# A change to a kernel

A Trainium2 kernel in raw Bass. Each change is traced through the code before it is run; then its result is given, and at the end why.

## The inputs

From the reference program:

~~~python
D_MODEL = 2048
BATCH = 1
SEQ = 256
DEPTH = 2
CHUNK = 64
N_META = 16
N_MIXERS = 2
N_MLA = (DEPTH + N_MIXERS - 1) // N_MIXERS
N_LRU = DEPTH // N_MIXERS
MLA_HEADS = 16
Q_LORA = 512
KV_LORA = 512
QK_NOPE = 128
QK_ROPE = 64
V_HEAD = 128
ROPE_THETA = 10000.0
Q_BLOCK = 128
D_RNN = D_MODEL
RNN_BLOCKS = 16
RNN_BW = D_RNN // RNN_BLOCKS
CONV_W = 4
LRU_C = 8.0
D_FF = -(-8 * D_MODEL // (3 * 256)) * 256
RMS_EPS = 1e-6
NEG_BIG = -1e30
HEAD_DIM = 64
HALF_DIM = HEAD_DIM // 2
N_MIXERS_2 = 4
N_HEADS_PER_MIXER = 8
MIX_WIDTH = N_MIXERS_2 * N_HEADS_PER_MIXER * HEAD_DIM
IN_COLS = 4 * MIX_WIDTH + N_HEADS_PER_MIXER
N_QK_NORMED = 3
DILATED_SEGMENTS = ((128, 1), (512, 4), (2048, 16))
MOBA_BLOCK = 256
MOBA_TOPK = 3
MOBA_Q_CHUNK = 64
NEG = -1e30
SCALE = HEAD_DIM ** -0.5
_drawn_inputs = setup_inputs
def setup_inputs(seed=0):
    out = dict(first_inputs(seed))
    for name, value in second_inputs(seed + 1).items():
        if name != "x":
            out[name + "_2"] = value
    return out
def setup_inputs(seed=0):
    import zlib
    import numpy as np
    out = dict(_drawn_inputs(seed))
    spreads = {}
    factors = {'norm_mix': 4.079,
     'mla_q_norm': 8.0,
     'mla_kv_norm': 8.0,
     'lru_b_gate_a': 8.0,
     'lru_b_gate_x': 8.0,
     'norm_gain_2': 4.891,
     'q_norm_gain_2': 8.0,
     'k_norm_gain_2': 8.0}
    for name, (base, spread) in spreads.items():
        noise = np.random.default_rng([zlib.crc32(name.encode()), seed]).standard_normal(out[name].shape)
        drawn = base * np.exp(spread * noise) if base else spread * noise
        out[name] = __import__('jax').numpy.asarray(drawn.astype(out[name].dtype))
    for name, factor in factors.items():
        out[name] = (out[name] * factor).astype(out[name].dtype)
    return out
~~~

## The kernel

This version passes the check below. Parts that the changes do not touch are left out, as marked.

~~~python
from contextlib import ExitStack
import concourse.bass as bass
import numpy as np
from concourse import mybir
F32 = mybir.dt.float32
F32R = mybir.dt.float32r
ALU = mybir.AluOpType
ACT = mybir.ActivationFunctionType
X = mybir.AxisListType.X
P = 128
D = 2048
KD = D // P
META = 16
SEQ = 256
T = META + SEQ
# ... lines 16 to 25 left out
VH = 128
# ... lines 27 to 32 left out
HD = 64
# ... lines 34 to 94 left out
def build(nc, xT, vecs, tables, wf, mla_w_in, mla_w_uq, mla_w_ukv, mla_w_o, lru_w_in, lru_y_gates,
          lru_w_o, ffn_w_gu, ffn_w_down, w_in_2, w_out_2, outT):
    VC, NV = vector_columns()
    TC, NT = table_columns()
    with ExitStack() as ctx:
        sems = {}
        def sem(name):
            sems[name] = ctx.enter_context(nc.semaphore(name))
            return sems[name]
        def sb(name, shape, dt=F32, stack=ctx):
            return stack.enter_context(nc.sbuf_tensor(name, shape, dt))
        h = sb("h", [P, KD, T])
        x_hi = sb("x_hi", [P, KD, T], F32R)
        x_lo = sb("x_lo", [P, KD, T], F32R)
# ... lines 109 to 111 left out
        tab = sb("tab", [P, NT])
        vec = sb("vec", [P, NV])
        sq = sb("sq", [P, 2, 2, T])
        acc = sb("acc", [P, 2, T])
# ... lines 116 to 143 left out
        with ExitStack() as s:
            yb = sb("yb", [P, KD, SEQ], F32, s)
            xb = sb("xb", [P, 4, T + CONV - 1], F32, s)
            xc = sb("xc", [P, 4, T], F32, s)
# ... lines 148 to 150 left out
            li = sb("li", [P, 4, T], F32, s)
            la = sb("la", [P, 4, T], F32, s)
            lb = sb("lb", [P, 4, T], F32, s)
            lt = sb("lt", [P, 4, T], F32, s)
            lvec = sb("lvec", [P, 6, KD], F32, s)
        with ExitStack() as s:
# ... lines 157 to 162 left out
            t2 = sb("t2", [P, 4, SEQ], F32, s)
            v2 = sb("v2", [P, 2, SEQ], F32, s)
            s2 = sb("s2", [P, 4, 384], F32, s)
            p2 = sb("p2", [P, 4, 384], F32, s)
# ... lines 167 to 172 stand in the diff
            a, b = TC[name]
            return tab[rows, a:b]
        def vc(name, i=0, n=1):
            if isinstance(i, int):
# ... lines 177 to 187 left out
        slot_done = sem("slot_done")
        pair_free = [sem("pair0_free"), sem("pair1_free")]
# ... lines 190 to 194 left out
        sq_made = sem("sq_made")
        acc_made = sem("acc_made")
# ... lines 197 to 242 left out
        sig_made = sem("sig_made")
        abt_made = sem("abt_made")
        arg_made = sem("arg_made")
# ... lines 246 to 249 left out
        wf_ready = sem("wf_ready")
        f_made = sem("f_made")
        fT_made = sem("fT_made")
        f_turned = sem("f_turned")
# ... lines 254 to 259 stand in the diff
        ss2_made = sem("ss2_made")
        ln2_made = sem("ln2_made")
        rstd2_made = sem("rstd2_made")
        y2_made = sem("y2_made")
        rot2_made = sem("rot2_made")
# ... lines 265 to 286 left out
        def after(place, turns, slots=4, blocks=1):
# ... lines 288 to 293 left out
        LRU = after(FFN[0], 2 * (FT + 4))
        LRT = 2
        LWO = after(LRU, 4, 4 * LRT, LRT)
# ... lines 297 to 315 left out
        N_FFN1 = N_MIX1.next(KD, scaled=False)
# ... lines 317 to 325 left out
        def cols(w, k0, kn, col, n=256):
            v = w.rearrange("(k p) n -> p k n", p=P)[:, k0:k0 + kn, :]
            return v[:, :, col:col + n] if isinstance(col, int) else v[:, :, bass.ds(col, n)]
# ... lines 329 to 332 left out
        W8 = 8 * 256
# ... lines 334 to 337 left out
        def _(sp):
            def load(n, rn, src, kn, width, first=False):
                if not first:
                    sp.wait_ge(lo_made, n - RAW + 1 + 4 * rn)
                sp.dma_start(slot_view(raw, n % RAW, kn, width), src).then_inc(landed[n % RAW], 16)
# ... lines 343 to 346 left out
            def tokens_in(i):
                sp.dma_start(h[:, 4 * i:4 * i + 4, :], xv[:, 4 * i:4 * i + 4, :]).then_inc(x_in[i], 16)
            tokens_in(0)
            sp.dma_start(vec[:], vecs).then_inc(vecs_in, 16)
            sp.dma_start(slot_view(raw, 0, 8, 256)[:, 0:4, :], cols(mla_w_in, 0, 4, 0)).then_inc(first_in, 16)
            sp.dma_start(slot_view(raw, 0, 8, 256)[:, 4:8, :], cols(mla_w_in, 4, 4, 0)).then_inc(landed[0], 16)
            tokens_in(1)
            load(1, 0, cols(mla_w_in, 0, 8, 256), 8, 256, True)
            tokens_in(2)
            load(2, 0, cols(mla_w_in, 8, 8, 0), 8, 256, True)
            tokens_in(3)
            load(3, 0, cols(mla_w_in, 8, 8, 256), 8, 256, True)
            sp.dma_start(tab[:], tables).then_inc(tables_in, 16)
            latents(1)
            load(8, 0, cols(mla_w_in, 0, KD, Q_LORA + KV_LORA - ROPE, P), KD, P)
            with sp.Fori(0, HEADS // 2) as r:
# ... lines 363 to 370 stand in the diff
                for half in range(2):
                    with sp.Fori(0, FT) as r:
                        for i in range(4):
                            load(up_place(f, half).n + i, r,
                                 cols(ffn_w_gu[f], 8 * (i // 2), 8, FF * (i % 2) + FH * half + 256 * r), 8, 256)
                    with sp.Fori(0, 4) as r:
                        for i in range(4):
                            load(down_place(f, half).n + i, r,
                                 cols(ffn_w_down[f], KH * half + 11 * (i // 2), 11, 512 * r + 256 * (i % 2)), 11, 256)
            square(WO, mla_w_o)
            ffn(0)
            with sp.Fori(0, 4) as r:
                for part in range(2):
                    for i in range(4 - 2 * part):
                        load(LRU.n + 4 * part + i, LRT * r,
                             cols(lru_w_in, 8 * (i // 2), 8, D * part + 512 * r + 256 * (i % 2)), 8, 256)
# ... lines 387 to 393 stand in the diff
            sp.wait_ge(slot_done, B2.n)
            sp.dma_start(wf_raw[:].rearrange("p a b -> p (a b)"), wf).then_inc(wf_in, 16)
            with sp.Fori(0, 2) as layer:
                with sp.Fori(0, UNITS) as u:
                    for part in range(2):
                        for i in range(4):
                            src = w2[:, bass.ds(KD * layer + 8 * (i // 2), 8),
                                     bass.ds(MIX * (2 * part + i % 2) + 256 * u, 256)]
                            load(B2.n + 4 * part + i, 2 * u + LT * layer, src, 8, 256)
                with sp.Fori(0, 4) as r:
# ... lines 404 to 407 left out
            sp.wait_ge(pair_free[0], end.p[0])
            sp.wait_ge(pair_free[1], end.p[1])
            sp.dma_start(outT.rearrange("(k p) t -> p k t", p=P), h[:, :, META:T]).then_inc(out_done, 16)
            sp.wait_ge(out_done, 16)
        @block.tensor
        def _(pe):
            def use_slot(n, rn, kn, width, k0, a_hi, a_lo, outs, first, last, moving_weights=False, at_chunk=None,
                         more=None):
                if n != IN.n:
                    pe.wait_ge(lo_made, n + 1 + 4 * rn)
                hi, lo = slot_view(w_hi, n % 2, kn, width), slot_view(w_lo, n % 2, kn, width)
                for k in range(kn):
                    if n == IN.n and k % 4 == 0:
                        pe.wait_ge((first_lo, lo_made)[k // 4], 1)
                    if at_chunk is not None:
                        at_chunk(k0 + k)
                    for out, c in outs:
                        for i, (w, a) in enumerate(((hi, a_hi), (hi, a_lo), (lo, a_hi))):
                            if moving_weights:
                                l, r = a[:, k0 + k, c], w[:, k, :]
                            else:
                                l, r = w[:, k, c], a[:, k0 + k, :]
                            mm = pe.matmul(out, l, r, start=first and k == 0 and i == 0,
                                           stop=last and k == kn - 1 and i == 2)
                if more:
                    mm = more()
                mm.then_inc(slot_done, 1)
            def bank(b, n=T, rows=slice(0, P)):
                return ps[rows, b, 0:n]
            def pair_wait(x, count):
                if not isinstance(count, int) or count > 0:
                    pe.wait_ge(pair_free[x], count)
            def turn(place, rn, rp, kn, a_hi, a_lo, tokens, at_chunk=None, behind=None, values=False,
                     more=None):
                for i in range(4):
                    x, last = i % 2, i >= 2
                    if not last:
                        pair_wait(x, place.p[x] + rp)
                    moving = values and x == 0
                    use_slot(place.n + i, rn, kn, 256, kn * last, a_hi, a_lo,
                             [(bank(2 * x + m, 256 if moving else tokens), slice(P * m, P * m + P)) for m in range(2)],
                             not last, last, moving, at_chunk if x == 0 else None, (more or {}).get(i))
                    if behind and i in behind:
                        behind[i]()
            def turns(place, count, kn, a_hi, a_lo, tokens, at_chunk=None, behind=None, add=0):
                turn(place, add, add, kn, a_hi, a_lo, tokens, at_chunk, behind)
                with pe.Fori(1, count) as r:
                    turn(place, r + add, r + add, kn, a_hi, a_lo, tokens)
            def sum_squares(nm, blocks, tokens, b=4, sym=0):
                pe.wait_ge(acc_made, nm.a0 + blocks + 1 + 9 * sym)
                for i in range(2):
                    mm = pe.matmul(bank(b, tokens), ones[:], acc[:, i, 0:tokens], start=i == 0, stop=i == 1)
                mm.then_inc(ss_made, 1)
            def normed(nm, sym=0):
                def at_chunk(k):
# ... lines 463 to 479 left out
            def project(hs, r):
# ... lines 481 to 490 left out
                for k in range(4):
                    for i, (w, a) in enumerate(passes):
                        mm = pe.matmul(bank(2), w[:, k, 0:P], a[:, k, :], start=k == 0 and i == 0, stop=k == 3 and i == 2)
# ... lines 494 to 496 left out
                for k in range(4):
                    for i, (w, a) in enumerate(passes):
                        mm = pe.matmul(bank(3), w[:, k, P:2 * P], a[:, k, :], start=k == 0 and i == 0, stop=k == 3 and i == 2)
                mm.then_inc(slot_done, 1)
            def turn_values(hs, r):
                pe.wait_ge(vt_out, hs + 1 + 2 * r)
                for tt in range(3):
                    tn = min(P, T - P * tt)
                    mm = pe.transpose(ps[0:tn, 3, VH * tt:VH * tt + VH], vT[:, P * tt:P * tt + tn], tb("ident"))
                mm.then_inc(v_turned, 1)
            def scores(hs, r):
# ... lines 508 to 512 left out
                for i, (q0, _, keys) in enumerate(QT):
                    out = (ps[:, 4, 0:128], ps[:, 4, 128:384], ps[:, 5, 0:T])[i]
                    pe.matmul(out, qn[:, u, q0:q0 + P], kn[:, u, 0:keys], start=True, stop=False)
                    mm = pe.matmul(out, qr[:, q0:q0 + P], kr[:, 0:keys], start=False, stop=True)
                mm.then_inc(ms_made, 1)
            def turn_probs(hs, r):
# ... lines 519 to 521 left out
                for i, (q0, row, keys) in enumerate(QT):
                    a, b = QV[i]
                    rows = slice(row, row + b - a)
                    base = (0, 128, 384)[i]
                    for kt in range(-(-keys // P)):
                        n = min(P, keys - P * kt)
                        out = (ps[0:n, 6, a:b], ps[0:n, 6, T + a - 80:T + b - 80], ps[0:n, 7, 384:448])[kt]
                        mm = pe.transpose(out, ms[rows, base + P * kt:base + P * kt + n],
                                          tab[rows, idn + row:idn + row + b - a])
                mm.then_inc(mpt_made, 1)
            def values(hs, r):
                u = hs % 2
                pe.wait_ge(mpt_out, hs + 1 + 2 * r)
                pe.wait_ge(pair_free[1], HEAD.p[1] + hs + 1 + 2 * r)
# ... lines 536 to 558 left out
            def ffn(f, nm, tokens):
                for half in range(2):
# ... lines 561 to 563 left out
                    def hidden(k):
                        pe.wait_ge(hid_ready, FT * (2 * f + half) + k // 2 + 1)
                    turns(down_place(f, half), 4, 11, hid_hi[:, :, 0:tokens], hid_lo[:, :, 0:tokens], tokens, hidden)
            ffn(0, N_FFN0, T)
            def lru_turn(r, at_chunk=None):
                turn(LRU, LRT * r, LRT * r, 8, xh, xl, T, at_chunk,
                     {1: lambda: sum_squares(N_MIX1, 8, T)} if at_chunk else None)
                def gates(x):
                    n = LRU.n + 6 + x
                    if x or not isinstance(r, int):
                        pe.wait_ge(sig_made, 2 * x + 4 * r)
                    for c in range(2):
                        pe.wait_ge(xc_ready, 2 * x + c + 1 + 4 * r)
                        for g in range(2):
                            at = slice(W8 + P * (2 * c + g), W8 + P * (2 * c + g + 1))
                            hi, lo = w_hi[:, n % 2, at], w_lo[:, n % 2, at]
                            for i, (w, a) in enumerate(((hi, xc_hi), (hi, xc_lo), (lo, xc_hi))):
                                mm = pe.matmul(bank(4 + 2 * c + g), w, a[:, 2 * x + c, :], start=i == 0, stop=i == 2)
                    return mm
                turn(after(LRU, 1), LRT * r, LRT * r, 8, x_hi[:, :, META:T], x_lo[:, :, META:T], SEQ,
                     more={2: lambda: gates(0), 3: lambda: gates(1)})
            lru_turn(0, normed(N_MIX1))
            with pe.Fori(1, 4) as r:
                lru_turn(r)
            def split_pairs(count):
                def at_chunk(k):
# ... lines 590 to 596 stand in the diff
            with pe.Fori(0, 2) as layer:
                def scores2(u):
# ... lines 599 to 604 stand in the diff
                        rows = slice(64 * (hd % 2), 64 * (hd % 2) + 64)
                        q, k = qk[rows, hd // 2, :], qk[rows, 2 + hd // 2, :]
                        if m == 1:
                            pe.matmul(ps[:, 4 + hd, 0:256], k[:, 0:P], q, start=True, stop=True)
                            mm = pe.matmul(ps[:, 4 + hd, 256:384], k[:, P:256], q[:, P:256], start=True, stop=True)
                            continue
                        low, high = ps[:, 4 + hd, 0:128], ps[:, 4 + hd, 128:384]
# ... lines 612 to 626 stand in the diff
                        pe.wait_ge(sp_made, before(u, STICK) + 1 + 2 * layer)
                        for hd in range(4):
                            w = p2[:, hd, :]
                            pe.matmul(ps[:, 4 + hd, 0:256], tb("after"), w[:, 0:256], start=True, stop=False)
                            pe.matmul(ps[:, 4 + hd, 128:256], tb("ones"), w[:, 256:384], start=False, stop=True)
                            mm = pe.matmul(ps[:, 4 + hd, 256:384], tb("after"), w[:, 256:384], start=True, stop=True)
                        mm.then_inc(after_made, 1)
                    else:
                        pe.wait_ge(p_made, 2 * (before(u, NORMED) + 1 + PER_LAYER[NORMED] * layer))
                        for hd in range(4):
                            for a in (0, 128, 256):
                                mm = pe.transpose(ps[:, 4 + hd, a:a + P], s2[:, hd, a:a + P], tb("ident"))
                        mm.then_inc(pt_made, 1)
                def values2(u):
                    pe.wait_ge(pt_ready, 2 * (u + 1 + UNITS * layer))
                    for hd in range(4):
# ... lines 643 to 646 left out
                        mm = pe.matmul(out[:, P:256], v2[:, 1, vh], p2[:, hd, 256:384], start=False, stop=True)
                    mm.then_inc(o_made, 1)
                def head_squares(u):
                    if unit_kind(u)[1]:
                        pe.wait_ge(sq2_made, before(u, NORMED) + 1 + PER_LAYER[NORMED] * layer)
                        for x in range(2):
                            mm = pe.matmul(ps[:, 5 + x, :], tb("pairs"),
                                           t1[:, 2 * x:2 * x + 2, :].rearrange("p a t -> p (a t)"), start=True, stop=True)
                        mm.then_inc(ss2_made, 1)
                def rotate(u):
                    if unit_kind(u)[2]:
                        pe.wait_ge(y2_made, before(u, ROTATED) + 1 + PER_LAYER[ROTATED] * layer)
                        for x in range(2):
                            mm = pe.matmul(ps[:, 6 + x, :], tb("swap"),
                                           qk[:, 2 * x:2 * x + 2, :].rearrange("p a t -> p (a t)"), start=True, stop=True)
                        mm.then_inc(rot2_made, 1)
                rl = LT * layer
                sum_squares(N_B2, 8, SEQ, sym=layer)
                for u in range(UNITS):
                    place = after(B2, 2 * u)
                    turn(place, rl, rl, 8, xh2, xl2, SEQ, normed(N_B2, layer) if u == 0 else None)
                    if u == 0:
# ... lines 669 to 671 left out
                        for k in range(1, KD):
                            pe.matmul(ps[0:8, 7, 0:SEQ], wf_hl[:, k, 0:8], xl2[:, k, :], start=False, stop=False)
                            mm = pe.matmul(ps[0:16, 7, 0:SEQ], wf_hl[:, k, :], xh2[:, k, :], start=False, stop=k == KD - 1)
                        mm.then_inc(f_made, 1)
                    else:
                        turn_probs2(u - 1)
                    def turn_forget():
                        pe.wait_ge(fT_made, 1 + layer)
                        for tt in range(2):
                            for part in range(2):
                                mm = pe.matmul(ps[:, 4, 8 * tt:8 * tt + 8], fT[:, P * tt:P * tt + P],
                                               tab[0:16, TC["ident"][0] + 8 * part:TC["ident"][0] + 8 * part + 8],
                                               start=part == 0, stop=part == 1)
                        mm.then_inc(f_turned, 1)
                    def sum_forget():
                        pe.wait_ge(f_ready, 1 + layer)
                        pe.matmul(ps[:, 4, 16:24], tb("upto8"), lf[:, 2, 0:8], start=True, stop=True)
# ... lines 689 to 694 stand in the diff
                        else:
                            turn_forget()
                        head_squares(u)
                    behind = {0: behind_first, 2: lambda u=u: rotate(u)}
                    if u == 0:
                        behind[1] = sum_forget
                    turn(after(place, 1), rl, rl, 8, xh2, xl2, SEQ, behind=behind, values=True)
# ... lines 702 to 711 left out
        def _(act):
            def hi(n, rn, width):
                act.wait_ge(landed[n % RAW], 16 * (n // RAW + 1) + 16 * rn)
                if n >= 2:
                    act.wait_ge(slot_done, n - 1 + 4 * rn)
                act.activation(w_hi[:, n % 2, 0:width], raw[:, n % RAW, 0:width], ACT.Copy).then_inc(hi_made, 1)
            def square(nm, src, b, tokens, sym=0):
                if b >= 2:
                    act.wait_ge(acc_made, nm.a0 + b + 9 * sym)
                act.activation(sq[:, b % 2, :, 0:tokens], src, ACT.Square).then_inc(sq_made, 1)
# ... lines 722 to 732 left out
            def split(src, blocks, tokens):
                for b in blocks:
                    act.activation(x_hi[:, 2 * b:2 * b + 2, 0:tokens], src[:, 2 * b:2 * b + 2, :], ACT.Copy).then_inc(sp_hi, 1)
# ... lines 736 to 738 left out
            def turn(place, rn, width, read_out, tail, before_last=None):
                hi(place.n + 2, rn, width)
                if before_last:
                    before_last()
                hi(place.n + 3, rn, width)
                if tail:
                    hi(place.n + 4, rn, tail)
                read_out(0)
                if tail:
                    hi(place.n + 5, rn, tail)
                read_out(1)
            def nothing(x):
                pass
            def turns(place, count, width, read_out=lambda r: nothing, tail=None, add=0, begin=0):
                with act.Fori(begin, count - 1) as r:
                    turn(place, r + add, width, read_out(r), width)
                turn(place, count - 1 + add, width, read_out(count - 1), tail)
            def squares_of(place, nm, tokens, add=0, sym=0):
                def of(r):
                    def one(x):
                        act.wait_ge(pair_free[x], place.p[x] + 1 + r + add)
                        act.activation(sq[:, x, :, 0:tokens], h[:, bass.ds(4 * r + 2 * x, 2), T - tokens:T],
                                       ACT.Square).then_inc(sq_made, 1)
                    return one
# ... lines 763 to 863 left out
            def into_norm(place, width, nm, gain, tokens, begin=0):
                squares = squares_of(place, nm, tokens)
                with act.Fori(begin, 3) as r:
                    turn(place, r, width, squares(r), width)
                hi(place.n + 2, 3, width)
                hi(place.n + 3, 3, width)
                scaled_upper(nm, range(8), gain, tokens)
                hi(place.n + 4, 3, W8)
                squares(3)(0)
                hi(place.n + 5, 3, W8)
                scaled_upper(nm, range(8, 12), gain, tokens)
                squares(3)(1)
                scaled_upper(nm, range(12, 16), gain, tokens)
            def ffn_gain(f):
                return lambda c: vc("norm_ffn", KD * f + c)
# ... lines 879 to 917 left out
            def gate_functions(r, chunks):
# ... lines 919 to 924 left out
                e.then_inc(abt_made, 1)
            def roots(r):
                act.wait_ge(arg_made, r + 1)
                act.activation(lb[:], lb[:], ACT.Sqrt).then_inc(root_made, 1)
            def gelu(r):
                for x in range(2):
                    act.wait_ge(pair_free[x], LRU.p[x] + 2 + LRT * r)
                y = yb[:, bass.ds(4 * r, 4), :]
                act.activation(y, y, ACT.Gelu_apprx_tanh).then_inc(gelu_made, 1)
            def lru_turn(r, first, before_tail=None):
                rn = LRT * r
                def conv_out(x):
                    for c in (2 * x, 2 * x + 1):
                        act.wait_ge(conv_step, 16 * r + 8 * x + 6 + c % 2 + 1)
                        act.activation(xc_hi[:, c, :], xc[:, c, :], ACT.Copy).then_inc(xch_made, 1)
                def sigmoids(x):
                    act.wait_ge(slot_done, LRU.n + 4 + x + 3 + 4 * rn)
                    for c in (2 * x, 2 * x + 1):
# ... lines 943 to 945 left out
                        s.then_inc(sig_made, 1)
# ... lines 947 to 965 left out
                if before_tail:
                    act.wait_ge(slot_done, LRU.n + 8 + 4 * rn)
# ... lines 968 to 974 left out
            with act.Fori(1, 3) as r:
                lru_turn(r, False)
            def finished_chunks(blocks):
# ... lines 978 to 998 stand in the diff
            for b in range(8):
                act.wait_ge(xn_made, N_FIN.x0 + 2 * b + 2)
                square(N_B2, hv[:, 2 * b:2 * b + 2, :], b, SEQ)
            act.wait_ge(wf_in, 16)
            with act.Fori(0, 2) as layer:
# ... lines 1004 to 1007 left out
                upper(N_B2, KD, x_hi, SEQ, layer)
# ... lines 1009 to 1030 left out
                for u in range(UNITS):
# ... lines 1032 to 1034 left out
                    def queries_keys(x):
                        act.wait_ge(slot_done, n + x + 3 + 4 * rl)
# ... lines 1037 to 1040 left out
                        c.then_inc(pair_free[x], 1)
                        if is_normed and x == 1:
                            act.wait_ge(pair_free[1], B2.p[1] + 2 * u + 1 + rl)
# ... lines 1044 to 1048 left out
                    def head_rsqrt():
                        if u == 0:
                            act.wait_ge(f_chain, 3 + 3 * layer)
                            act.activation(lf[:, 1, :], lf[:, 1, :], ACT.Exp, scale=-1.0).then_inc(f_act, 1)
# ... lines 1053 to 1086 left out
        def _(dve):
            def lo(n, rn, width):
                dve.wait_ge(hi_made, n + 1 + 4 * rn)
                dve.tensor_tensor(w_lo[:, n % 2, 0:width], raw[:, n % RAW, 0:width],
                                  w_hi[:, n % 2, 0:width].bitcast(F32), ALU.subtract).then_inc(lo_made, 1)
# ... lines 1092 to 1116 left out
            def split(src, blocks, tokens, count):
                for b in blocks:
                    dve.wait_ge(sp_hi, count + b + 1)
                    dve.tensor_tensor(x_lo[:, 2 * b:2 * b + 2, 0:tokens], src[:, 2 * b:2 * b + 2, :],
                                      x_hi[:, 2 * b:2 * b + 2, 0:tokens].bitcast(F32), ALU.subtract).then_inc(sp_ready, 1)
# ... lines 1122 to 1124 left out
            def turn(place, rn, width, read_out, tail):
                lo(place.n + 2, rn, width)
                lo(place.n + 3, rn, width)
                if tail:
                    lo(place.n + 4, rn, tail)
                read_out(0)
                if tail:
                    lo(place.n + 5, rn, tail)
                read_out(1)
            def turns(place, count, width, read_out, tail=None, begin=0):
                with dve.Fori(begin, count - 1) as r:
                    turn(place, r, width, read_out(r), width)
                turn(place, count - 1, width, read_out(count - 1), tail)
            def add_residual(place, tokens, nm=None, add=0, sym=0):
                def of(r):
                    def one(x):
                        dve.wait_ge(slot_done, place.n + x + 3 + 4 * (r + add))
                        hv = h[:, bass.ds(4 * r + 2 * x, 2), T - tokens:T]
                        dve.tensor_tensor(hv, ps[:, 2 * x:2 * x + 2, 0:tokens], hv, ALU.add).then_inc(pair_free[x], 1)
                        if nm is not None and not (isinstance(r, int) and r == 0 and x == 0):
                            b = 2 * r + x - 1
                            dve.wait_ge(sq_made, b + (nm.sq0 + 1) + 8 * sym)
                            dve.wait_ge(acc_made, b + (nm.a0 + 1) + 9 * sym)
                            dve.tensor_tensor(acc[:, :, 0:tokens], acc[:, :, 0:tokens],
                                              sq[:, 1 - x, :, 0:tokens], ALU.add).then_inc(acc_made, 1)
                    return one
                return of
            def rest_of_residual(place, width, tokens, nm, tail, begin=1, add=0, sym=0):
                ro = add_residual(place, tokens, nm, add, sym)
                for r in range(begin, 1):
                    turn(place, r + add, width, ro(r), width)
                with dve.Fori(1, 3) as r:
                    turn(place, r + add, width, ro(r), width)
                turn(place, 3 + add, width, ro(3), tail)
                accumulate(nm, 7, tokens, sym)
            def into_norm(place, width, nm, gain, tokens, begin=0):
                ro = add_residual(place, tokens, nm)
                def scaled_lower(chunks):
                    for c in chunks:
                        dve.wait_ge(xhi_made, nm.hi0 + c + 1)
                        dve.scalar_tensor_tensor(x_lo[:, c, 0:tokens], h[:, c, T - tokens:T], gain(c),
# ... lines 1166 to 1172 stand in the diff
                scaled_lower(range(8))
                lo(place.n + 4, 3, W8)
                ro(3)(0)
                lo(place.n + 5, 3, W8)
                ro(3)(1)
                scaled_lower(range(8, 12))
                accumulate(nm, 7, tokens)
                scaled_lower(range(12, 16))
            def rms(tokens):
                return rstd[:, 0:tokens].unsqueeze(1).broadcast_to([P, 2, tokens])
# ... lines 1183 to 1211 left out
            dve.tensor_scalar(eps_r[:], ps[:, 6, 0:T], EPS / D, EPS * EPS, ALU.mult, ALU.add).then_inc(eps_r_made, 1)
# ... lines 1213 to 1218 left out
            def latent_mean(nm, b):
                dve.wait_ge(ss_made, nm.n0 + 1)
                dve.scalar_tensor_tensor(mean_eps[:], ps[:, b, 0:T], 1.0 / Q_LORA, eps_r[:],
                                         ALU.mult, ALU.add).then_inc(eps_added, 1)
# ... lines 1223 to 1296 left out
            def ffn_gain(f):
                return lambda c: vc("norm_ffn", KD * f + c)
            into_norm(WO, W8, N_FFN0, ffn_gain(0), T, 1)
            def ffn(f, nm, tokens, next_norm, next_gain):
                for half in range(2):
                    place = up_place(f, half)
                    base = FT * (2 * f + half)
                    def read_out(r):
                        def one(x):
                            if x == 0:
                                dve.wait_ge(slot_done, place.n + 3 + 4 * r)
                                dve.wait_ge(rstd_made, nm.n0)
                                dve.tensor_tensor(sil[:, :, 0:tokens], ps[:, 0:2, 0:tokens], rms(tokens),
                                                  ALU.mult).then_inc(pair_free[0], 1)
                                return
                            dve.wait_ge(slot_done, place.n + 4 + 4 * r)
                            dve.tensor_tensor(gated[:, :, 0:tokens], ps[:, 2:4, 0:tokens], rms(tokens),
                                              ALU.mult).then_inc(pair_free[1], 1)
                            dve.wait_ge(pair_free[1], place.p[1] + 1 + r)
# ... lines 1316 to 1336 left out
            def factors():
# ... lines 1338 to 1343 left out
                e, s, s_s, sp = (lvec[:, i, :] for i in (1, 2, 4, 5))
                link(dve.tensor_scalar(s, e, 2.0, None, ALU.add))
# ... lines 1346 to 1349 left out
                link(dve.memset(sp, 1.0 / (2 * terms + 1)))
                for i in range(terms - 1, -1, -1):
                    link(dve.tensor_tensor(sp, sp, s_s, ALU.mult))
                    link(dve.tensor_scalar(sp, sp, 1.0 / (2 * i + 1), None, ALU.add))
                link(dve.scalar_tensor_tensor(sp, sp, 2.0, s, ALU.mult, ALU.mult))
                link(dve.tensor_scalar(s, lam, -1.0, 0.0, ALU.mult, ALU.max))
                link(dve.tensor_tensor(sp, sp, s, ALU.add))
# ... lines 1357 to 1366 stand in the diff
                dve.wait_ge(scan_step, 1 + 5 * r)
                for c in range(4):
                    dve.tensor_tensor_scan(xc[:, c, :], la[:, c, :], lb[:, c, :], 0.0,
                                           ALU.mult, ALU.add).then_inc(scan_step, 1)
                dve.wait_ge(gelu_made, 1 + r)
                for i in range(2):
                    dve.wait_ge(scan_step, 1 + 2 * i + 2 + 5 * r)
                    two = yb[:, bass.ds(4 * r + 2 * i, 2), :]
                    dve.tensor_tensor(two, two, xc[:, 2 * i:2 * i + 2, META:T], ALU.mult).then_inc(lru_out, 1)
            def lru_turn(r, first, before_tail=None):
                rn = LRT * r
                def x_half(x):
                    dve.wait_ge(slot_done, LRU.n + x + 3 + 4 * rn)
                    if first:
                        dve.wait_ge(rstd_made, N_MIX1.n0)
                    dve.tensor_tensor(xb[:, 2 * x:2 * x + 2, CONV - 1:], ps[:, 2 * x:2 * x + 2, 0:T], rms(T),
                                      ALU.mult).then_inc(pair_free[x], 1)
                def conv(x):
                    dve.wait_ge(pair_free[x], LRU.p[x] + 1 + rn)
# ... lines 1386 to 1422 left out
                for x in range(2):
# ... lines 1424 to 1426 left out
                    dve.wait_ge(slot_done, LRU.n + 4 + x + 3 + 4 * rn)
                    dve.tensor_tensor(yb[:, bass.ds(4 * r + 2 * x, 2), :], ps[:, 2 * x:2 * x + 2, 0:SEQ], rms(T)[:, :, META:T],
                                      ALU.mult).then_inc(pair_free[x], 1)
                if before_tail:
                    before_tail((4, 5))
            lru_turn(0, True)
            with dve.Fori(1, 3) as r:
# ... lines 1434 to 1450 stand in the diff
                    clear(N_B2)
                if c % 2 and c > 1:
                    accumulate(N_B2, c // 2 - 1, SEQ)
# ... lines 1454 to 1459 stand in the diff
                norm(N_B2, h[:, :, META:T], KD, lambda c: vc("norm_2", KD * layer + c), x_hi, x_lo, SEQ, layer)
                dve.wait_ge(wfhi_made, 1 + layer)
                dve.tensor_tensor(wf_hl[:, :, 8:16], chunk_at(wf_raw, layer).rearrange("p (a b) -> p a b", b=8),
                                  wf_hl[:, :, 0:8].bitcast(F32), ALU.subtract).then_inc(wf_ready, 1)
                clear(N_B2, layer + 1)
                S4 = ps[:, 4:8, 0:384]
                def masked_scores(u):
# ... lines 1467 to 1475 left out
                    dve.scalar_tensor_tensor(s2[:], S4, SCALE2, mask, ALU.mult, ALU.add).then_inc(s_masked, 1)
                    dve.wait_ge(s_masked, 1 + nd)
                    if unit_kind(u)[0] == 3:
                        fd = u % 2 + 2 * layer
                        dve.wait_ge(cq_made, 1 + layer)
                        for tt, (a, b) in enumerate(((0, 128), (128, 384))):
                            c = cq[:, tt, 4 * (u % 2):4 * (u % 2) + 4].unsqueeze(2).broadcast_to([P, 4, b - a])
                            dve.tensor_tensor(s2[:, :, a:b], s2[:, :, a:b], c, ALU.add).then_inc(cum_added, 1)
# ... lines 1484 to 1486 left out
                def probabilities(u):
                    if unit_kind(u)[0] == 1:
# ... lines 1489 to 1491 left out
                        dve.scalar_tensor_tensor(p2[:], s2[:], 0.0, p2[:], ALU.max, ALU.add).then_inc(stick_chain, 1)
# ... lines 1493 to 1503 left out
                def turned(u):
                    if unit_kind(u)[0] == 1:
# ... lines 1506 to 1509 left out
                        for i in range(2):
                            half = tb("stick").unsqueeze(1).broadcast_to([P, 2, 384])
# ... lines 1512 to 1516 left out
                def gated_result(u):
                    dve.wait_ge(o_made, u + 1 + UNITS * layer)
                    dve.wait_ge(pair_free[1], B2.p[1] + 2 * u + 2 + rl)
                    dve.tensor_tensor(yT[:, 2 * u:2 * u + 2, :], ps[:, 4, :].rearrange("p (a t) -> p a t", a=2),
                                      g2[:], ALU.mult).then_inc(y_made, 1)
                for u in range(UNITS):
# ... lines 1523 to 1542 left out
                    else:
                        dve.wait_ge(f_turned, 1 + layer)
                        bias = vec[:, bass.ds(VC["fb2"] + 8 * layer, 8)].unsqueeze(1).broadcast_to([P, 2, 8])
                        dve.tensor_tensor(lf[:, 0, :].rearrange("p (a b) -> p a b", a=2),
                                          ps[:, 4, 0:16].rearrange("p (a b) -> p a b", a=2), bias, ALU.add).then_inc(f_chain, 1)
                        dve.wait_ge(f_chain, 1 + 3 * layer)
                        dve.scalar_tensor_tensor(lf[:, 1, :], lf[:, 0, :], -1.0, lf[:, 0, :],
                                                 ALU.mult, ALU.max).then_inc(f_chain, 1)
# ... lines 1551 to 1556 stand in the diff
                        gi = (0, 0, 1, 2)[m] + 3 * layer
                        for x, gain in enumerate(("qg2", "kg2")):
                            y = dve.scalar_tensor_tensor(qk[:, 2 * x:2 * x + 2, :], qk[:, 2 * x:2 * x + 2, :], vc(gain, gi),
                                                         t2[:, 2 * x:2 * x + 2, :], ALU.mult, ALU.mult)
                        y.then_inc(y2_made if rotated else qk_made, 1)
                    if u == 0:
# ... lines 1563 to 1568 stand in the diff
                        dve.wait_ge(y2_made, 1 + rd)
                        dve.tensor_tensor(t1[:], qk[:], cos4, ALU.mult).then_inc(t2_made, 1)
                    lo(n + 7, rl, W8)
                    lo(n + 8, rl, W8)
                    if rotated:
# ... lines 1574 to 1577 left out
                        dve.tensor_tensor(qk[:], t1[:], t2[:], ALU.add).then_inc(qk_made, 1)
# ... lines 1579 to 1630 left out
~~~

## The check

Each version is built for the chip and then run in the instruction-level simulator with its race detector on. The run must end, and the outputs must be finite and agree with the reference within bounds. A version can fail by a data race, a semaphore race, a deadlock, NaN or inf, wrong values, a read of memory that it has not written, or a refusal by the build. The simulator fills memory that was never written with NaN and refuses most reads of bytes that still belong to an earlier tile.

## Change 1, to the kernel above

~~~diff
--- before.py
+++ after.py
@@ -167,6 +167,8 @@
             g2 = sb("g2", [P, 2, SEQ], F32, s)
             st2 = sb("st2", [P, 3, 8], F32, s)
             lf = sb("lf", [P, 3, 16], F32, s)
+            lf_wide = sb("lf_wide", [P, 2, P], F32, s)
+            cum_rows = sb("cum_rows", [P, SEQ], F32, s)
             cq = sb("cq", [P, 2, 8], F32, s)
         ps = ctx.enter_context(nc.psum_tensor("ps", [P, 8, 512], F32))
         def tb(name, rows=slice(0, P)):
@@ -254,6 +256,9 @@
         f_chain = sem("f_chain")
         f_act = sem("f_act")
         f_ready = sem("f_ready")
+        wide_cleared = sem("wide_cleared")
+        rows_summed = sem("rows_summed")
+        rows_made = sem("rows_made")
         cq_summed = sem("cq_summed")
         cq_made = sem("cq_made")
         sq2_made = sem("sq2_made")
@@ -363,8 +368,8 @@
                 for i in range(2):
                     load(HEAD.n + 2 * i, r, cols(mla_w_uq, 0, 4, (2 * r + i) * QK, QK), 4, QK)
                     load(HEAD.n + 2 * i + 1, r, cols(mla_w_ukv, 0, 4, (2 * r + i) * 256, 256), 4, 256)
-            def square(place, w):
-                with sp.Fori(0, 4) as r:
+            def square(place, w, begin=0):
+                with sp.Fori(begin, 4) as r:
                     for i in range(4):
                         load(place.n + i, r, cols(w, 8 * (i // 2), 8, 512 * r + 256 * (i % 2)), 8, 256)
             def ffn(f):
@@ -387,7 +392,10 @@
                 for x in range(2):
                     load(LRU.n + 6 + x, LRT * r,
                          lru_y_gates[:, bass.ds(2 * r + x, 1), :], 1, WG)
-            square(LWO, lru_w_o)
+            for half in range(2):
+                for i in range(4):
+                    load(LWO.n + 4 * half + i, 0, cols(lru_w_o, 8 * half, 8, 256 * i), 8, 256)
+            square(LWO, lru_w_o, 2)
             ffn(1)
             w2 = w_in_2.rearrange("l d n -> (l d) n").rearrange("(k p) n -> p k n", p=P)
             wo2 = w_out_2.rearrange("l d n -> (l d) n").rearrange("(k p) n -> p k n", p=P)
@@ -590,7 +598,19 @@
                     if k % 2 == 0:
                         pe.wait_ge(sp_ready, count + k // 2 + 1)
                 return at_chunk
-            turns(LWO, 4, 8, x_hi[:, :, 0:SEQ], x_lo[:, :, 0:SEQ], SEQ, split_pairs(0))
+            scan_hi, scan_lo = x_hi[:, :, 0:SEQ], x_lo[:, :, 0:SEQ]
+            for half in range(2):
+                for i in range(4):
+                    if half == 0:
+                        if i < 2:
+                            pair_wait(i, LWO.p[i])
+                        else:
+                            pe.wait_ge(sig_made, 16)
+                    use_slot(LWO.n + 4 * half + i, 0, 8, 256, 8 * half, scan_hi, scan_lo,
+                             [(bank(2 * i + m, SEQ), slice(P * m, P * m + P)) for m in range(2)],
+                             half == 0, half == 1, at_chunk=split_pairs(0) if i == 0 else None)
+            with pe.Fori(2, 4) as r:
+                turn(LWO, r, r, 8, scan_hi, scan_lo, SEQ)
             ffn(1, N_FFN1, SEQ)
             sum_squares(N_FIN, 8, SEQ)
             xh2, xl2 = x_hi[:, :, 0:SEQ], x_lo[:, :, 0:SEQ]
@@ -599,6 +619,8 @@
                     m, is_normed, _ = unit_kind(u)
                     if is_normed:
                         pe.wait_ge(qk_made, before(u, NORMED) + 1 + PER_LAYER[NORMED] * layer)
+                    if m == 3:
+                        pe.wait_ge(rows_made, 1 + layer)
                     if u > 0:
                         pe.wait_ge(y_made, u + UNITS * layer)
                     for hd in range(4):
@@ -612,15 +634,12 @@
                         forget = m == 3
                         mm = pe.matmul(low, q[:, 0:P], k[:, 0:P], start=True, stop=not forget)
                         if forget:
-                            def of(tt):
-                                i = 8 * tt + 4 * (u % 2) + hd
-                                return lf[:, 2, i:i + 1].broadcast_to([P, P])
-                            pe.matmul(low, of(0), tb("upto8"), start=False, stop=True)
+                            i = TC["ident"][0] + rows.start + 4 * (u % 2) + hd
+                            select = tab[rows, i:i + 1].broadcast_to([HD, P])
+                            pe.matmul(low, select, cum_rows[rows, 0:P], start=False, stop=True)
                         mm = pe.matmul(high, q[:, P:256], k, start=True, stop=not forget)
                         if forget:
-                            pe.matmul(high[:, 0:P], of(0), tb("upto8"), start=False, stop=False)
-                            pe.matmul(high[:, P:256], of(0), tb("ones8"), start=False, stop=False)
-                            mm = pe.matmul(high[:, P:256], of(1), tb("upto8"), start=False, stop=True)
+                            mm = pe.matmul(high, select, cum_rows[rows, :], start=False, stop=True)
                     mm.then_inc(s_made, 1)
                 def turn_probs2(u):
                     if unit_kind(u)[0] == 1:
@@ -689,6 +708,10 @@
                         pe.matmul(ps[:, 4, 24:32], tb("ones8"), lf[:, 2, 0:8], start=True, stop=False)
                         pe.matmul(ps[:, 4, 24:32], tb("upto8"), lf[:, 2, 8:16], start=False,
                                   stop=True).then_inc(cq_summed, 1)
+                        pe.matmul(ps[:, 7, 0:P], lf_wide[:, 0, :], tb("upto8"), start=True, stop=True)
+                        pe.matmul(ps[:, 7, P:256], lf_wide[:, 0, :], tb("ones8"), start=True, stop=False)
+                        pe.matmul(ps[:, 7, P:256], lf_wide[:, 1, :], tb("upto8"), start=False,
+                                  stop=True).then_inc(rows_summed, 1)
                     def behind_first(u=u):
                         if u > 0:
                             values2(u - 1)
@@ -978,21 +1001,22 @@
                 act.wait_ge(lru_out, 6)
                 split(yb, blocks, SEQ)
             lru_turn(3, False, finished_chunks)
+            gelu(3)
+            hi(LWO.n + 2, 0, W8)
             gate_functions(3, (0, 1))
             gate_functions(3, (2, 3))
+            hi(LWO.n + 3, 0, W8)
             roots(3)
-            gelu(3)
-            hi(LWO.n + 2, 0, W8)
+            hi(LWO.n + 4, 0, W8)
             for b in (6, 7):
                 act.wait_ge(lru_out, b + 1)
                 split(yb, (b,), SEQ)
-            hi(LWO.n + 3, 0, W8)
+            hi(LWO.n + 5, 0, W8)
             lwo_squares = squares_of(LWO, N_FFN1, SEQ)
-            hi(LWO.n + 4, 0, W8)
-            lwo_squares(0)(0)
-            hi(LWO.n + 5, 0, W8)
-            lwo_squares(0)(1)
-            into_norm(LWO, W8, N_FFN1, ffn_gain(1), SEQ, 1)
+            for i in range(4):
+                hi(LWO.n + 6 + i, 0, W8)
+                lwo_squares(i // 2)(i % 2)
+            into_norm(LWO, W8, N_FFN1, ffn_gain(1), SEQ, 2)
             ffn(1, N_FFN1, SEQ, N_FIN, None)
             rsqrt(N_FIN, D, SEQ)
             hv = h[:, :, META:T]
@@ -1166,7 +1190,7 @@
                                                  x_hi[:, c, 0:tokens].bitcast(F32), ALU.mult, ALU.subtract).then_inc(x_ready, 1)
                 for r in range(begin, 1):
                     turn(place, r, width, ro(r), width)
-                with dve.Fori(1, 3) as r:
+                with dve.Fori(max(begin, 1), 3) as r:
                     turn(place, r, width, ro(r), width)
                 lo(place.n + 2, 3, width)
                 lo(place.n + 3, 3, width)
@@ -1357,10 +1381,14 @@
                 link(dve.tensor_scalar(lvec[:, 1, :], sp, -LRU_C, None, ALU.mult))
                 link(dve.tensor_scalar(lvec[:, 2, :], sp, -2.0 * LRU_C, None, ALU.mult))
                 dve.tensor_scalar(lvec[:, 3, :], sp, LRU_C, None, ALU.mult).then_inc(lvec_chain, 1)
+            def gated_inputs():
+                dve.tensor_tensor(xc[:], xc[:], li[:], ALU.mult)
+            def root_arguments():
+                dve.scalar_tensor_tensor(lb[:], lb[:], 1.0, lt[:], ALU.add, ALU.mult).then_inc(arg_made, 1)
             def scan_arguments(r):
                 dve.wait_ge(abt_made, 2 + 2 * r)
-                dve.tensor_tensor(xc[:], xc[:], li[:], ALU.mult)
-                dve.scalar_tensor_tensor(lb[:], lb[:], 1.0, lt[:], ALU.add, ALU.mult).then_inc(arg_made, 1)
+                gated_inputs()
+                root_arguments()
             def scans(r):
                 dve.wait_ge(root_made, 1 + r)
                 dve.tensor_tensor(lb[:], lb[:], xc[:], ALU.mult).then_inc(scan_step, 1)
@@ -1434,17 +1462,28 @@
                 lru_turn(r, False)
             lru_turn(3, False, lambda blocks: split(yb, blocks, SEQ, 0))
             clear(N_FFN1)
-            scan_arguments(3)
+            dve.wait_ge(sig_made, 16)
+            gated_inputs()
+            lo(LWO.n + 2, 0, W8)
+            dve.wait_ge(abt_made, 8)
+            root_arguments()
+            lo(LWO.n + 3, 0, W8)
             scans(3)
-            lo(LWO.n + 2, 0, W8)
+            lo(LWO.n + 4, 0, W8)
             split(yb, (6, 7), SEQ, 0)
-            lo(LWO.n + 3, 0, W8)
-            lwo = add_residual(LWO, SEQ, N_FFN1)
-            lo(LWO.n + 4, 0, W8)
-            lwo(0)(0)
             lo(LWO.n + 5, 0, W8)
-            lwo(0)(1)
-            into_norm(LWO, W8, N_FFN1, ffn_gain(1), SEQ, 1)
+            for i in range(4):
+                x = i % 2
+                lo(LWO.n + 6 + i, 0, W8)
+                dve.wait_ge(slot_done, LWO.n + 5 + i)
+                hv = h[:, 2 * i:2 * i + 2, META:T]
+                dve.tensor_tensor(hv, ps[:, 2 * i:2 * i + 2, 0:SEQ], hv, ALU.add).then_inc(pair_free[x], 1)
+                if i > 0:
+                    dve.wait_ge(sq_made, N_FFN1.sq0 + i)
+                    dve.wait_ge(acc_made, N_FFN1.a0 + i)
+                    dve.tensor_tensor(acc[:, :, 0:SEQ], acc[:, :, 0:SEQ], sq[:, 1 - x, :, 0:SEQ],
+                                      ALU.add).then_inc(acc_made, 1)
+            into_norm(LWO, W8, N_FFN1, ffn_gain(1), SEQ, 2)
             ffn(1, N_FFN1, SEQ, N_FIN, None)
             def final_squares(c):
                 if c == 0:
@@ -1454,6 +1493,8 @@
             norm(N_FIN, h[:, :, META:T], KD, lambda c: vc("norm_final", c), None, None, SEQ, behind=final_squares)
             accumulate(N_B2, 7, SEQ)
             dve.wait_ge(xn_made, N_FIN.x0 + KD)
+            dve.memset(lf_wide[:], 0.0).then_inc(wide_cleared, 1)
+            dve.wait_ge(wide_cleared, 1)
             with dve.Fori(0, 2) as layer:
                 rl = LT * layer
                 start(B2, W8, rl)
@@ -1551,6 +1592,9 @@
                         dve.tensor_scalar(lf[:, 2, :], lf[:, 0, :], -1.0, 0.0, ALU.mult, ALU.max).then_inc(f_chain, 1)
                         dve.wait_ge(f_chain, 3 + 3 * layer)
                         dve.wait_ge(f_act, 2 + 2 * layer)
+                        for c in (0, HD):
+                            dve.tensor_tensor(lf_wide[:, :, c:c + 8], lf[:, 2, :].rearrange("p (a b) -> p a b", a=2),
+                                              lf[:, 1, :].rearrange("p (a b) -> p a b", a=2), ALU.add)
                         dve.tensor_tensor(lf[:, 2, :], lf[:, 2, :], lf[:, 1, :], ALU.add).then_inc(f_ready, 1)
                     if is_normed:
                         dve.wait_ge(rstd2_made, 1 + nd)
@@ -1563,6 +1607,8 @@
                         dve.wait_ge(cq_summed, 1 + layer)
                         dve.tensor_scalar(cq[:].rearrange("p a b -> p (a b)"), ps[:, 4, 16:32], -SCALE2, None,
                                           ALU.mult).then_inc(cq_made, 1)
+                        dve.wait_ge(rows_summed, 1 + layer)
+                        dve.tensor_copy(cum_rows[:], ps[:, 7, 0:SEQ]).then_inc(rows_made, 1)
                     if rotated:
                         cos4 = tb("cos")[:, 0:SEQ].unsqueeze(1).broadcast_to([P, 4, SEQ])
                         sin4 = tb("sin")[:, 0:SEQ].unsqueeze(1).broadcast_to([P, 4, SEQ])
~~~

### Trace

1. Hunks in order.
- SBUF: adds `lf_wide` [128,2,128] and `cum_rows` [128,256], 1 KiB per partition each.
- Semaphores: adds `wide_cleared`, `rows_summed`, `rows_made`.
- SP: `square` gets `begin`; the first two LWO turns load as 8 slots, k-half outermost.
- PE, LWO: 8 slots over banks 0..7, then `turn` for r = 2, 3.
- PE, `scores2`: waits `rows_made`; one-hot `select` times `cum_rows` replaces the `lf` broadcasts.
- PE, `sum_forget`: three matmuls into bank 7, columns 0:256.
- ACT: `gelu(3)` and the `hi` calls are moved; four squares; `into_norm` begins at 2.
- DVE: `Fori(max(begin, 1), 3)`; `scan_arguments` is split; new LWO loop; memset, `lf_wide` adds, copy of bank 7 to `cum_rows`.

2. Do loads and uses agree for LWO? SP loads slot n+4*half+i with `cols(lru_w_o, 8 * half, 8, 256 * i)`. PE uses that slot with k0 = 8*half and banks 2i, 2i+1. For i=3, half=1, that is slot n+7, k 8..15, columns 768..1023, banks 6 and 7, `start` false. The output chunk pair 2i = 6 matches `h[:, 2 * i:2 * i + 2]`. The rolled part begins at r=2, slot n+8. The data agree.

3. Are banks 4..7 free at half 0? They last held the gate products, read by the sigmoids. Each LRU turn gives four `sig_made` increments (`2 * x + 4 * r`), so `pe.wait_ge(sig_made, 16)` is reached after the fourth turn's last sigmoid. Banks 0..3 use `pair_wait`. Each bank's accumulation has one `start`, and no other group enters that bank between halves.

4. Does the ACT/DVE/PE interleave stop?
- ACT hi(n+2) needs slot_done n+1, so PE slot n, which needs `sp_ready` 4 and the tail's lo(n).
- DVE lo(n+2) follows; `root_arguments` needs abt_made 8, issued by ACT before hi(n+3).
- ACT hi(n+3) needs PE slot n+1; `roots(3)` then needs arg_made 4, which DVE issues before lo(n+3).
- ACT hi(n+4) needs slot n+2, whose lo is already issued.
- DVE scans give lru_out 7 and 8; ACT splits blocks 6 and 7; DVE lo(n+4) and its splits give sp_ready 8; PE slot n+4 proceeds.
- ACT hi(n+5) needs only slot n+3.
No cycle appears. The early split of blocks 0..3 is in omitted lines.

5. The four-trip loop. i=0: lo(n+6), slot_done n+5, banks 0:2, pair_free[0] to p+1. i=2: slot_done n+7, banks 4:6, pair_free[0] to p+2. i=3: slot_done n+8, pair_free[1] to p+2. PE `turn(LWO, 2, 2)` waits for p+2, so both counts are right. ACT hi(n+6+i) needs slot_done n+5+i; each PE slot has the lo from the preceding trip. The accumulator waits sq0+i and a0+i equal the helper's with b=i-1. `into_norm` at r=2 continues with b=3. ACT rewrites sq[:,0] at i=2 after the residual that follows the i=1 add on the strict-FIFO Vector queue.

6. Is `li` ready for `gated_inputs` after sig_made 16? The sigmoid lines are omitted in part; `s.then_inc(sig_made, 1)` sits on the last of each chunk, and `li` is consistent with being a sigmoid output. ACT's copies of `xc` precede the gate matmuls. The later `lb * xc` read is behind `root_made`. No printed line gives a fault. `gelu(3)` keeps its `pair_free` waits, and `scans` keeps gelu_made 4.

7. Forget algebra. `lf_wide` column c+j for c=0, 64 carries head j; other columns come from the memset, with `wide_cleared` waited before the loop. Bank 7 row m holds the scaled cumulative sum in 0:128 and `ones8` of part 0 plus `upto8` of part 1 in 128:256, as the removed terms did. For hd=3, u odd: rows 64:128, identity column 64+4+3=71, so `select` picks cum_rows row 71, head 7. K is 64 for both operands and both start at partition 64. The second high matmul covers all 256 columns its `start` matmul wrote. Values are preserved. Later reads of `cum_rows` wait on `rows_made`.

8. Is bank 7 free when `sum_forget` writes it? The forget projection in `ps[0:16, 7]` was turned into `fT`, and PE waited `fT_made` in `turn_forget`. The entry is ordered.

9. Is bank 7 held until DVE has copied it? PE at u=0, second turn: after slot n+4 come `turn_forget` and `head_squares(0)`, banks 5 and 6; after n+5, `sum_forget`; after n+6, `rotate(0)`. The latter writes `ps[:, 6 + x, :]`, so x=1 is all 512 columns of bank 7. Its only wait is `pe.wait_ge(y2_made, before(u, ROTATED) + 1 + ...)`, value 1 in layer 0.
DVE at u=0: the gain multiply does `y.then_inc(y2_made if rotated else qk_made, 1)`; only afterwards come `dve.wait_ge(rows_summed, 1)` and `dve.tensor_copy(cum_rows[:], ps[:, 7, 0:SEQ])`. So y2_made can be 1 with the copy not begun.

10. Does another wait close this? PE slot n+6 waits for lo_made n+7. DVE's printed calls after the copy are lo(n+7) and lo(n+8); lo(n+6) belongs before them, in omitted lines, and none lies between the y multiply and the copy. Slot n+6 has `last` true, hence no `pair_wait`. `rows_made` is waited by PE only for m == 3, later. `rotate` has no wait on it. Slot n+7, behind lo(n+7), would order later writers, but `rotate(0)` precedes slot n+7. Slot n+6 takes time, which is no ordering. The Trainium skill's PSUM page wants bank and quadrant guarded by a semaphore, since a TensorE write against a VectorE read collides.

11. Is unit 0 rotated? `unit_kind` is omitted. Columns are taken at 256*u, 512 per mixer, so unit 0 belongs to mixer 0. `(0, 0, 1, 2)[m]` suggests mixers 0, 2 and 3 are normed; the stick mixer 1 and forget mixer 3 usually carry no position rotation. The `cq` work of u=0 also fills the gap between `y2_made` and its wait in the rotated branch. Rotation of unit 0 is probable, not proved. If it is not rotated, lo(n+7) orders the copy before the next bank 7 write in `scores2(0)`.

12. Space cannot be totalled; growth is 2 KiB at most. The LWO restructuring and the forget algebra hold. The leading suspicion is the unordered bank 7 pair: DVE's `tensor_copy` into `cum_rows` against PE's `rotate(0)` with x=1. It depends on unit 0 being rotated, and a detector that goes by semaphore order would report it in layer 0. The forecast is a data race, with a pass remaining possible if mixer 0 is not rotated.

Verdict before the run: it fails with a data race (chance of passing: 36 in 100).

### Result

The version failed with a data race.

~~~text
PsumBankConflict: PSUM bank conflict (core 0): PE WRITE(ps) and the earlier DVE READ(ps) both use PSUM bank 7, partitions 0-31, and nothing orders them: the earlier instruction is DVE instruction #1186 and engine PE is only synchronized with DVE instructions through #1184.
Prior Instruction I-16218 : DVE TensorCopy wait:S[rows_summed]>=R[DVE_tmp_16132] out=[dt.float32@cum_rows_set:[[256, 128], [1, 256]]] in=[dt.float32@ps_set+3584:[[4096, 128], [1, 256]]]  update:S[rows_made]++1
Current Instruction I-8111 :  PE Matmult out=[dt.float32@ps_set+3584:[[4096, 128], [1, 512]]] in=[dt.float32@qk_set+512:[[1024, 128], [1, 512]], dt.float32@tab_set+384:[[3248, 128], [1, 128]]] start_tensor_calc=True stop_tensor_calc=True tile_size=(128, 128) tile_position=(0, 0)  update:S[rot2_made]++1
~~~

## Trying a fix

Step 9 found it: PE I-8111, updating `rot2_made`, is `rotate(0)` with x=1 on bank 7. DVE #1186, I-16218, is the `cum_rows` copy; synchronization through #1184 stops short of it. `rotate(0)` must also wait for this layer's `rows_made`.

~~~diff
--- before.py
+++ after.py
@@ -676,4 +676,6 @@
                     if unit_kind(u)[2]:
                         pe.wait_ge(y2_made, before(u, ROTATED) + 1 + PER_LAYER[ROTATED] * layer)
+                        if u == 0:
+                            pe.wait_ge(rows_made, 1 + layer)
                         for x in range(2):
                             mm = pe.matmul(ps[:, 6 + x, :], tb("swap"),
~~~

The wait orders the bank 7 read before the overwrite in both layers. `sum_forget` precedes `rotate(0)` on PE, and the copy precedes `lo(n + 7)` on DVE, so no cycle forms. `rows_made` rises once per layer, so `1 + layer` fits. No space is added. The remaining risk is a fault hidden behind this one, in the forget unit's `select` matmuls or the second layer; their traced algebra and ordering hold, so a pass is likely. Chance of passing: 88 in 100.

The patched version passed the check.

The pass confirms the `rows_made` wait: it orders `rotate(0)` behind the copy in both layers and cures the fault, though the patched version was not run on a chip. It gives up the overlap of the x=0 matmul, which writes only bank 6, with the `cq` scaling and the copy. Issuing the copy before DVE's gain multiply is another place to mend (not run). The LWO hunks passed only together with the rest.

## Why change 1 failed

The rule that decides the case is that two engines using one PSUM bank and quadrant need an ordering between them. It comes from the Trainium skill's PSUM page, which gives a collision error with mostly wrong data for colliding reads. Before the change DVE had no row sums to read from bank 7, and the forget projection there was guarded by `fT_made`. On a chip an early rotate would also overwrite the sums; it is exposed whenever the two meet (not run).

The trace in hindsight. The forecast was right. Step 9 decided it, and step 10 closed the other waits, partly on the left-out place of lo(n+6).

Step 7, "Later reads of `cum_rows` wait on `rows_made`", holds: the wait stands under `if m == 3`, and the only printed PE reads, the `forget` matmuls, are also m == 3. Inexact: step 5, "each PE slot has the lo from the preceding trip". In trip i the awaited PE slot is n+4+i, and its lo was issued two trips earlier or before the loop; the conclusion stands. Step 12, "growth is 2 KiB at most", is right: 1 KiB plus 1 KiB.

Step 11 guessed from the left-out `unit_kind`; the message shows a rotate matmul reaching bank 7 behind the copy, and the pass with a wait added only for `u == 0` bears out that it was unit 0's. Steps 4 and 6 also leaned on left-out lines; the patched version keeps those LWO changes and passes.

To carry over. When a change parks a new result in a PSUM bank, find the next use of that bank and quadrant by a different engine and check that some wait, its own, an earlier one on its engine or a chain of waits, orders it behind the new read. A count that stands for an instruction issued just before the read does not.
